# A change to a kernel

A Trainium2 kernel in Tile for eight cores. Each change is traced through the code before it is run; then its result is given, and at the end why.

## The inputs

From the reference program:

~~~python
D_MODEL = 2048
BATCH = 1
SEQ = 256
DEPTH = 1
CHUNK = 64
EPS = 1e-6
A_WIDTH = D_MODEL
A_GROUPS = 8
A_GROUP_W = A_WIDTH // A_GROUPS
A_BLOCK = 128
B_HEAD_DIM = 128
B_HEADS = D_MODEL // B_HEAD_DIM
KV_LATENT = D_MODEL // 4
IDX_HEADS = D_MODEL // 128
IDX_DIM = 64
TOPK_MAX = 256
Q_BLOCK = 128
D_FF = ((8 * D_MODEL + 3 * 256 - 1) // (3 * 256)) * 256
SPLIT_SIZES = (2 * A_WIDTH, B_HEADS * B_HEAD_DIM, KV_LATENT, IDX_HEADS * IDX_DIM, IDX_DIM, IDX_HEADS, 2 * D_MODEL)
N_IN = 2 * A_WIDTH + B_HEADS * B_HEAD_DIM + KV_LATENT + IDX_HEADS * IDX_DIM + IDX_DIM + IDX_HEADS + 2 * D_MODEL
kernel_name = "hybrid_gmlp_dsa_block"
_first_inputs = setup_float32
_narrow_inputs = setup_float32
~~~

The reference program's inputs, by name, type and shape, before any split over the cores:

~~~text
x: bfloat16 [1, 256, 2048]
norm1_g: bfloat16 [1, 2048]
w_in: bfloat16 [1, 2048, 11856]
a_ln_g: bfloat16 [1, 2048]
a_ln_b: bfloat16 [1, 2048]
a_w_s: bfloat16 [1, 8, 128, 128]
a_b_s: bfloat16 [1, 8, 128]
kv_norm_g: bfloat16 [1, 512]
w_uk: bfloat16 [1, 512, 16, 128]
w_uv: bfloat16 [1, 512, 16, 128]
w_oa: bfloat16 [1, 2048, 2048]
w_ob: bfloat16 [1, 2048, 2048]
w_out: bfloat16 [1, 2048, 2048]
norm2_g: bfloat16 [1, 2048]
w_ff_gate: bfloat16 [1, 2048, 5632]
w_ff_up: bfloat16 [1, 2048, 5632]
w_ff_down: bfloat16 [1, 5632, 2048]
final_g: bfloat16 [2048]
~~~

## The kernel

This version passes the check below.

~~~python
import numpy as np
import concourse.bass as bass
import concourse.tile as tile
from concourse import mybir
BF = mybir.dt.bfloat16
F32 = mybir.dt.float32
ACT = mybir.ActivationFunctionType
ALU = mybir.AluOpType
AX = mybir.AxisListType
PEE = mybir.EngineType.PE
PLE = mybir.EngineType.Pool
SPE = mybir.EngineType.SP
C8 = ("core_a", "core_b", "hbm")
NEG = -1.0e30
GONE = -3.0e38
G = [list(range(8))]
EPS = 1e-6
def input_shard_spec():
    return {
        "a_ln_g": (None, C8),
        "a_ln_b": (None, C8),
        "a_w_s": (None, C8, None, None),
        "a_b_s": (None, C8, None),
        "w_uk": (None, None, C8, None),
        "w_uv": (None, None, C8, None),
        "w_oa": (None, None, C8),
        "w_ob": (None, None, C8),
        "w_out": (None, None, C8),
        "norm2_g": (None, C8),
        "w_ff_gate": (None, None, C8),
        "w_ff_up": (None, None, C8),
        "w_ff_down": (None, None, C8),
        "final_g": (C8,),
    }
def _tables():
    t = np.zeros((128, 256), np.float32)
    for p in range(128):
        t[p, p] = 1.0
        t[p, 128 + p % 32] = 1.0
        for rt in range(4):
            half, h2 = rt // 2, rt % 2
            t[p, 160 + rt * 16 + 2 * (4 * half + p // 32) + h2] = 1.0
    adm = np.zeros((8, 32, 256), np.float32)
    key = np.arange(256) // 64
    for c in range(8):
        for i in range(32):
            pos = (i // 16) * 128 + c * 16 + i % 16
            adm[c, i] = np.where(key <= pos // 64, 0.0, NEG)
    return t, adm
def kernel(tc, ins, outs):
    nc = tc.nc
    import ml_dtypes
    t_np, adm_np = _tables()
    t_d = nc.inline_tensor(t_np.astype(ml_dtypes.bfloat16), name="tbl")
    adm_d = nc.inline_tensor(adm_np, name="admt")
    with (
        tc.sbuf_pool(name="const", bufs=1) as cp,
        tc.sbuf_pool(name="wts", bufs=1) as wp,
        tc.sbuf_pool(name="acts", bufs=1) as ap,
        tc.sbuf_pool(name="tmp", bufs=2) as tp,
        tc.psum_pool(name="ps", bufs=1) as pp,
    ):
        ea = ap.tile([128, 2, 2048], BF, name="ea")
        eb = ap.tile([128, 2, 8, 256], BF, name="eb")
        ec = ap.tile([128, 2, 8, 256], BF, name="ec")
        ed = ap.tile([128, 2, 8, 256], BF, name="ed")
        qi = cp.tile([128, 8, 32], F32, name="qi")
        kT = cp.tile([128, 8, 32], F32, name="kT")
        cT = cp.tile([128, 8, 128], BF, name="cT")
        vsa = cp.tile([128, 8, 2, 2], F32, name="vsa")
        bias = cp.tile([128, 2, 256], BF, name="bias")
        s_all9 = cp.tile([128, 9, 4], F32, name="s_all")
        hst9 = cp.tile([128, 9, 2], F32, name="hst")
        s_all, hst = s_all9[:, 0:8], hst9[:, 0:8]
        css = cp.tile([128, 8, 1], F32, name="css")
        pk_all = cp.tile([80, 8, 32], F32, name="pk_all")
        c_part = cp.tile([128, 4, 2, 128], BF, name="c_part")
        shared = [ea, eb, ec, ed, qi, kT, cT, vsa, bias, hst, s_all, css, pk_all]
        with tc.collective(replica_groups=G, shared_outs=[t[:] for t in shared], sems=38) as cc:
            with tc.manual_schedule(engines={PEE, PLE, SPE, mybir.EngineType.DVE, mybir.EngineType.Activation}):
                _body(tc, nc, ins, outs[0], cc, cp, wp, ap, tp, pp, shared, c_part, s_all9, hst9, t_d, adm_d)
def _body(tc, nc, ins, out, cc, cp, wp, ap, tp, pp, shared, c_part, s_all9, hst9, t_d, adm_d):
    V, S, PE, GP, SY = nc.vector, nc.scalar, nc.tensor, nc.gpsimd, nc.sync
    ea, eb, ec, ed, qi, kT, cT, vsa, bias, hst, s_all, css, pk_all = shared
    c_all = ec[:, 0].rearrange("p r t -> p (r t)")[:, 0:1024].rearrange("p (r t) -> p r t", r=8)
    x = ins["x"]
    wv = ins["w_in"][0].rearrange("(k p) n -> p k n", p=128)
    SYNC = mybir.DependencyInfo(mybir.DependencyClass.Sync, mybir.DependencyReason.DATA)
    sems = list(cc.sems)
    def exch(dst, src, pat, kind="repeat", **kw):
        sem = sems.pop(0)
        kw[kind] = pat
        inc = cc.remote_dma_broadcast_einops(dst, src, remote_sem=sem, **kw)
        cc.wait_inc(sem, inc, acquire=[dst])
    def gather(dst, src):
        exch(dst, src, "R p t -> S p R t")
    paced = []
    pace = [4]
    gate_on = None
    SCALE = 128.0 ** -0.5
    def ld(out, in_):
        d = SY.dma_start(out=out, in_=in_)
        if len(paced) >= pace[0]:
            tc.add_manual_dep(d.ins, paced[-pace[0]].ins.name, SYNC, reason="pace")
        elif gate_on is not None:
            tc.add_manual_dep(d.ins, gate_on.ins.name, SYNC, reason="behind the exchange")
        paced.append(d)
    w_g = wp.tile([128, 16, 704], BF, name="w_g")
    w_up = wp.tile([128, 16, 704], BF, name="w_up")
    xn = w_up[:].rearrange("p k n -> p (k n)")[:, 0:4096].rearrange("p (a d) -> p a d", a=2)
    xr = x[0].rearrange("(a p) d -> p a d", p=128)
    tblb = cp.tile([128, 256], BF, name="tblb")
    identb = tblb[:, 0:128]
    g1n = cp.tile([16, 128], BF, name="g1n")
    w_v = wp.tile([128, 16, 256], BF, name="w_v", tag="wbig", bufs=5)
    def x_chunk(c):
        SY.dma_start(out=xn[:, :, c * 512 : (c + 1) * 512], in_=xr[:, :, c * 512 : (c + 1) * 512])
    x_chunk(0)
    S.dma_start(out=g1n[:], in_=ins["norm1_g"][0].rearrange("(k p) -> k p", p=128))
    SY.dma_start(out=tblb[:], in_=t_d[:, :])
    x_chunk(1)
    x_chunk(2)
    x_chunk(3)
    zeros = w_g[:].rearrange("p k n -> p (k n)")[:, 0:512]
    V.memset(zeros, 0.0)
    V.memset(hst9[:, 8, :], EPS)
    V.memset(s_all9[:, 8, :], EPS)
    V.memset(s_all9[:, 8, 1:2], 0.0)
    V.memset(s_all9[:, 8, 3:4], 0.0)
    tiny = cp.tile([128, 1], F32, name="tiny")
    V.memset(tiny[:], 0.0)
    S.activation(out=tiny[:], in_=tiny[:], func=ACT.Gelu_apprx_tanh)
    pid = SY.partition_id()
    vpid = V.partition_id()
    w_kw = wp.tile([128, 2, 80], BF, name="w_kw")
    w_qi = wp.tile([128, 16, 128], BF, name="w_qi", tag="t4", bufs=2)
    w_ck = wp.tile([128, 2, 512], BF, name="w_ck", tag="t4", bufs=2)
    def halves(t, src, n=4):
        w = t.shape[1] // n
        for i in range(n):
            ld(t[:, i * w : (i + 1) * w, :], src[:, i * w : (i + 1) * w])
    def big(name):
        return wp.tile([128, 16, 256], BF, name=name, tag="wbig", bufs=5)
    def wbig(name, off):
        t = big(name)
        halves(t, wv[:, :, bass.ds(pid * 256 + off, 256)])
        return t
    def wsq(name, key):
        t = big(name)
        halves(t, ins[key][0].rearrange("(k p) n -> p k n", p=128))
        return t
    for c in range(4):
        ld(w_v[:, c * 4 : c * 4 + 4, :], wv[:, c * 4 : c * 4 + 4, bass.ds(pid * 256 + 2048, 256)])
    small = cp.tile([10, 128], BF, name="small")
    pace[0] = 6
    for c, (i, key) in enumerate(((0, "kv_norm_g"), (4, "norm2_g"), (6, "a_ln_g"), (8, "a_ln_b"))):
        ld(w_qi[:, c * 4 : c * 4 + 4, :], wv[:, c * 4 : c * 4 + 4, bass.ds(pid * 128 + 6656, 128)])
        src = ins[key][0].rearrange("(a p) -> a p", p=128)
        SY.dma_start(out=small[i : i + src.shape[0], :], in_=src)
    ld(w_kw[:], wv[:, bass.ds(pid * 2, 2), slice(7680, 7760)])
    ld(w_ck[:], wv[:, bass.ds(pid * 2, 2), slice(6144, 6656)])
    pace[0] = 4
    w_q = big("w_q")
    wsn = cp.tile([128, 128], BF, name="wsn")
    adm = cp.tile([32, 256], F32, name="adm_s")
    bs = cp.tile([128, 128], F32, name="bs")
    bsr = cp.tile([1, 128], BF, name="bsr")
    for c in range(4):
        ld(w_q[:, c * 4 : c * 4 + 4, :], wv[:, c * 4 : c * 4 + 4, bass.ds(pid * 256 + 4096, 256)])
        if c == 2:
            SY.dma_start(out=wsn[:], in_=ins["a_w_s"][0, 0])
        elif c == 3:
            SY.dma_start(out=adm[:], in_=adm_d[bass.ds(pid, 1), :, :].rearrange("a p k -> (a p) k"))
            SY.dma_start(out=bsr[:], in_=ins["a_b_s"][0, 0:1, :])
    identf_t = cp.tile([128, 224], F32, name="identf")
    identf = identf_t[:, 0:128]
    esel = identf_t[:, 128:160]
    hmask = identf_t[:, 160:224].rearrange("p (r h) -> p r h", r=4)
    onesf = cp.tile([128, 128], F32, name="onesf")
    V.memset(onesf[:], 1.0)
    onesw = cp.tile([128, 128], BF, name="onesw")
    V.memset(onesw[:], 1.0)
    onesb = onesw[:, 0:1]
    mhalf = cp.tile([128, 4], F32, name="mhalf")
    V.memset(mhalf[:], -0.5)
    GP.tensor_copy(out=identf_t[:], in_=tblb[:, 0:224])
    def acc(shape, name):
        return pp.tile(shape, F32, name=name, tag="acc", bufs=4)
    def ptr(shape, name, dt=BF):
        return pp.tile(shape, dt, name=name, tag="tr", bufs=2)
    def psm(shape, name, dt=F32):
        return pp.tile(shape, dt, name=name, tag="sm", bufs=2)
    def t1k(shape, name, dt=F32):
        return tp.tile(shape, dt, name=name, tag="t1k", bufs=6)
    def rsqrt_mean(dst, src):
        GP.tensor_tensor(out=dst, in0=src, in1=mhalf[:, 0 : src.shape[-1]], op=ALU.pow)
    def rsqrt(dst, src, scale):
        n = src.shape[-1]
        t = tp.tile([src.shape[0], n], F32, name="rs_t")
        V.tensor_scalar(out=t[:], in0=src, scalar1=scale, scalar2=EPS, op0=ALU.mult, op1=ALU.add)
        GP.tensor_tensor(out=dst, in0=t[:], in1=mhalf[0 : src.shape[0], 0:n], op=ALU.pow)
    def bcast_hl(nat, on_act=False):
        hi = tp.tile([128, 2], BF, name="bc_h")
        E = GP if on_act else V
        E.tensor_copy(out=hi[:], in_=nat[:])
        hl = tp.tile([128, 2, 2], F32, name="bc_hl")
        E.tensor_copy(out=hl[:, 0], in_=hi[:])
        E.tensor_tensor(out=hl[:, 1], in0=nat[:], in1=hi[:], op=ALU.subtract)
        d = t1k([128, 2, 2, 128], "bc_e", BF)
        for i in range(2):
            for a in range(2):
                if on_act:
                    S.activation(out=d[:, i, a, :], in_=identb, func=ACT.Copy, scale=hl[:, i, a : a + 1])
                else:
                    V.tensor_scalar(out=d[:, i, a, :], in0=identb, scalar1=hl[:, i, a : a + 1], scalar2=None, op0=ALU.mult)
        return d
    def bcast_hl_mm(d, name, on_act=False):
        ps = psm([128, 2, 128], "bc_ps")
        for i in range(2):
            PE.matmul(ps[:].rearrange("p a t -> p (a t)"), onesw[:], d[:, i].rearrange("p a t -> p (a t)"), start=(i == 0), stop=(i == 1))
        r = cp.tile([128, 2, 128], F32, name=name)
        (S.copy if on_act else V.tensor_copy)(out=r[:], in_=ps[:])
        return r
    pwarm = acc([128, 512], "pwarm")
    def warm(n):
        for _ in range(n):
            PE.matmul(pwarm[:], zeros[:, 0:128], zeros, start=True, stop=True)
    warm(5)
    PE.matmul(pwarm[:, 0:256], zeros[:, 0:128], zeros[:, 0:256], start=True, stop=True)
    pg1 = ptr([128, 16], "pg1")
    PE.transpose(pg1[:], g1n[:], identb[0:16, 0:16])
    g1f = cp.tile([128, 16], F32, name="g1f")
    V.tensor_copy(out=g1f[:], in_=pg1[:])
    xh = ap.tile([128, 16, 256], BF, name="xh")
    xl = eb[:].rearrange("p a r t -> p (a r) t")
    junk = tp.tile([128, 256], BF, name="junk", bufs=1)
    pq = acc([128, 256], "pq")
    pqv = pq[:].rearrange("p (s a t) -> p s a t", s=8, a=2)
    def qi_mm(src, k, start, stop):
        PE.matmul(pqv, w_qi[:, k, :], src[:, k, :].rearrange("p (a s t) -> p s a t", a=2, s=8), start=start, stop=stop)
    vg = cp.tile([128, 2, 256], F32, name="vg", tag="C2", bufs=1)
    vst = cp.tile([128, 2, 2], F32, name="vst")
    ss = cp.tile([128, 2], F32, name="ss")
    rsx = cp.tile([128, 2], F32, name="rsx")
    pts = []
    pvs = [acc([128, 256], "pv") for _ in range(2)]
    def lo(k):
        V.scalar_tensor_tensor(out=xl[:, k, :], in0=pts[k // 4][:, k % 4, :], scalar=g1f[:, k : k + 1], in1=xh[:, k, :], op0=ALU.mult, op1=ALU.subtract)
    def v_mm(c):
        for tt in range(2):
            for k in range(c * 4, c * 4 + 4):
                PE.matmul(pvs[tt][:], xh[:, k, tt * 128 : (tt + 1) * 128], w_v[:, k, :], start=(k == 0), stop=(k == 15))
    for c in range(4):
        pt = (ptr if c % 2 else psm)([128, 4, 256], "pt", BF)
        for k4 in range(4):
            for tt in range(2):
                k = c * 4 + k4
                PE.transpose(pt[:, k4, tt * 128 : (tt + 1) * 128], xn[:, tt, k * 128 : (k + 1) * 128], identb)
        pts.append(pt)
        for k in range(c * 4, c * 4 + 4):
            if c == 3 or c == 0:
                V.tensor_scalar(out=xh[:, k, :], in0=pt[:, k % 4, :], scalar1=g1f[:, k : k + 1], scalar2=None, op0=ALU.mult)
            else:
                S.activation(out=xh[:, k, :], in_=pt[:, k % 4, :], func=ACT.Copy, scale=g1f[:, k : k + 1])
        for k in (range(4), (4,), (), range(5, 16))[c]:
            lo(k)
        if c == 3:
            v_mm(0)
    v_mm(1)
    v_mm(2)
    v_mm(3)
    for tt in range(2):
        S.activation(out=ed[:, 0].rearrange("p r t -> p (r t)"), in_=xn[:, tt, :], func=ACT.Square, accum_out=ss[:, tt : tt + 1])
    rs_t = tp.tile([128, 2], F32, name="rs_t")
    V.tensor_scalar(out=rs_t[:], in0=ss[:], scalar1=1.0 / 2048, scalar2=EPS, op0=ALU.mult, op1=ALU.add)
    rsqrt_mean(rsx[:], rs_t[:])
    xc = tp.tile([128, 2, 2, 256], BF, name="xc", tag="gu")
    V.tensor_copy(out=xc[:, 0], in_=xh[:, bass.ds(vpid * 2, 2), :])
    V.tensor_copy(out=xc[:, 1], in_=xl[:, bass.ds(vpid * 2, 2), :])
    pk = psm([80, 256], "pk")
    for k in range(16):
        qi_mm(xh, k, k == 0, False)
    for k in range(8):
        qi_mm(xl, k, False, False)
    for i in range(2):
        for k in range(2):
            PE.matmul(pk[:], w_kw[:, k, :], xc[:, i, k, :], start=(i == 0 and k == 0), stop=(i == 1 and k == 1))
    pk_own = t1k([80, 8, 2, 16], "pk_own")
    pk_copy = V.tensor_copy(out=pk_own[:], in_=pk[:].rearrange("p (a s t) -> p s a t", a=2, s=8))
    exch(pk_all[:], pk_own[:].rearrange("p s a t -> p s (a t)"), "R p S t -> S p R t", kind="rearrange")
    rxd = bcast_hl(rsx)
    for m in range(2):
        pcp = ptr([128, 2, 256], "pcp", F32)
        for i in range(2):
            for k in range(2):
                PE.matmul(pcp[:, i, :], w_ck[:, k, (2 * m + i) * 128 : (2 * m + i + 1) * 128], xc[:, 0, k, :], start=(k == 0), stop=(k == 1))
        (S.copy if m == 0 else V.tensor_copy)(out=c_part[:, 2 * m : 2 * m + 2], in_=pcp[:].rearrange("p i (b t) -> p i b t", b=2))
    for k in range(8, 16):
        qi_mm(xl, k, False, k == 15)
    rxb = bcast_hl_mm(rxd, "rxb", on_act=True)
    for tt in range(2):
        S.activation(out=vg[:, tt, :], in_=pvs[tt][:], func=ACT.Gelu_apprx_tanh, scale=rsx[:, tt : tt + 1], accum_out=vst[:, 0, tt : tt + 1])
    for tt in range(2):
        S.activation(out=ed[:, 0, 0, :], in_=vg[:, tt, :], func=ACT.Square, accum_out=vst[:, 1, tt : tt + 1])
    kT_own = cp.tile([128, 32], F32, name="kT_own")
    k_copy = V.tensor_reduce(out=kT_own[0:64, :], in_=pk_all[0:64].rearrange("p r t -> p t r"), axis=AX.X, op=ALU.add)
    qi_own = t1k([128, 8, 32], "qi_own")
    V.tensor_copy(out=qi_own[:].rearrange("p s t -> p (s t)"), in_=pq[:])
    gather(kT[0:64], kT_own[0:64])
    exch(qi[:], qi_own[:], "R p S t -> S p R t", kind="rearrange")
    exch(c_all, c_part[:].rearrange("p r b t -> p (r b) t"), "R p S t -> S p R t", kind="rearrange")
    gather(vsa[:].rearrange("p r a s -> p r (a s)"), vst[:].rearrange("p a s -> p (a s)"))
    wix = cp.tile([16, 4, 32], F32, name="wix")
    V.tensor_reduce(out=wix[:, 0, :], in_=pk_all[64:80].rearrange("p r t -> p t r"), axis=AX.X, op=ALU.add)
    V.tensor_copy(out=wix[:, 1:4, :], in_=wix[:, 0:1, :].to_broadcast([16, 3, 32]))
    xo = cp.tile([128, 2, 256], BF, name="xo")
    V.tensor_copy(out=xo[:], in_=xn[:, :, bass.ds(vpid * 256, 256)])
    qT = cp.tile([128, 2, 256], BF, name="qT")
    pqq = acc([128, 2, 256], "pqq")
    def q_mm(n, ks):
        for k in ks:
            PE.matmul(pqq[:, n, :], w_q[:, k, n * 128 : (n + 1) * 128], xh[:, k, :], start=(k == 0), stop=(k == 15))
    q_mm(0, range(16))
    rxf = rxb[:].rearrange("p a t -> p (a t)")
    nsr = cp.tile([128, 2], F32, name="nsr")
    V.tensor_scalar(out=nsr[:], in0=rsx[:], scalar1=-SCALE, scalar2=None, op0=ALU.mult)
    psr = cp.tile([128, 2], F32, name="psr")
    V.tensor_scalar(out=psr[:], in0=rsx[:], scalar1=SCALE, scalar2=None, op0=ALU.mult)
    rxc = cp.tile([128, 128], F32, name="rxc")
    V.tensor_copy(out=rxc[:], in_=rxf[:, bass.ds((vpid % 2) * 128, 128)])
    gt = [cp.tile([128, 2, 256], BF, name=f"g{nm}") for nm in "ab"]
    pgt = [None, None]
    def gate_mm(i, n, ks=range(16)):
        if n == 0 and ks[0] == 0:
            pgt[i] = acc([128, 2, 256], "pg")
        w = (w_ga, w_gb)[i]
        for k in ks:
            PE.matmul(pgt[i][:, n, :], w[:, k, n * 128 : (n + 1) * 128], xh[:, k, :], start=(k == 0), stop=(k == 15))
    def gate_act(i):
        gs = tp.tile([128, 2, 256], F32, name="gu")
        V.tensor_tensor(out=gs[:], in0=pgt[i][:], in1=rxf.unsqueeze(1).to_broadcast([128, 2, 256]), op=ALU.mult)
        th = tp.tile([128, 2, 256], BF, name="th", bufs=1)
        S.activation(out=th[:], in_=gs[:], func=ACT.Tanh, scale=0.5)
        V.tensor_scalar(out=gt[i][:], in0=th[:], scalar1=0.5, scalar2=0.5, op0=ALU.mult, op1=ALU.add)
    psm_w = psm([128, 16], "psm_w")
    PE.matmul(psm_w[:], wix[:].rearrange("p r t -> p (r t)"), identf[0:16, 0:16], start=True, stop=True)
    kTs = cp.tile([128, 2, 8, 16], F32, name="kTs")
    for half in range(2):
        V.tensor_tensor(
            out=kTs[half * 64 : half * 64 + 64].rearrange("p a r t -> p r a t"),
            in0=kT[0:64].rearrange("p r (a t) -> p r a t", a=2),
            in1=rxb[0:64].rearrange("p a (r t) -> p r a t", r=8),
            op=ALU.mult,
        )
    wm = cp.tile([128, 4, 16], F32, name="wm")
    V.tensor_tensor(out=wm[:], in0=hmask, in1=psm_w[:].unsqueeze(1).to_broadcast([128, 4, 16]), op=ALU.mult)
    wrt = cp.tile([128, 4], F32, name="wrt")
    V.tensor_reduce(out=wrt[:], in_=wm[:], axis=AX.X, op=ALU.add)
    pws = ptr([128, 128], "pws")
    PE.transpose(pws[:], wsn[:], identb)
    psml = ptr([128, 10], "psml")
    PE.transpose(psml[:], small[:], identb[0:10, 0:10])
    wsT = cp.tile([128, 128], BF, name="wsT")
    S.copy(out=wsT[:], in_=pws[:])
    GP.memset(wsT[64:128, 0:64], 0.0)
    kvg = cp.tile([128, 10], F32, name="kvg")
    S.copy(out=kvg[:], in_=psml[:])
    rl = None
    for hh2 in range(2):
        for half in range(2):
            pl = (acc if rl is None or hh2 == 0 else psm)([128, 256], "pl")
            pr = slice(hh2 * 64, (hh2 + 1) * 64)
            PE.matmul(pl[:], qi[pr, half * 4 : (half + 1) * 4, :].rearrange("p r t -> p (r t)"), kTs[pr].rearrange("p a r t -> p (a r t)"), start=True, stop=True)
            rt = half * 2 + hh2
            if rt == 3:
                c_sum = tp.tile([128, 4, 128], F32, name="gu")
                GP.tensor_tensor(out=c_sum[:], in0=c_all[:, 0:4], in1=c_all[:, 4:8], op=ALU.add)
                GP.tensor_tensor(out=c_sum[:, 0:2], in0=c_sum[:, 0:2], in1=c_sum[:, 2:4], op=ALU.add)
                GP.tensor_tensor(out=c_sum[:, 0], in0=c_sum[:, 0], in1=c_sum[:, 1], op=ALU.add)
                c_own = cp.tile([128, 128], BF, name="c_own")
                c_done = GP.tensor_tensor(out=c_own[:], in0=c_sum[:, 0], in1=rxc[:], op=ALU.mult)
                gather(cT[:], c_own[:])
            rn = tp.tile([128, 256], F32, name="rl", bufs=2)
            if rl is None:
                V.tensor_scalar(out=rn[:], in0=pl[:], scalar1=0.0, scalar2=wrt[:, rt : rt + 1], op0=ALU.max, op1=ALU.mult)
            else:
                re_ = t1k([128, 256], "re_")
                S.activation(out=re_[:], in_=pl[:], func=ACT.Relu)
                V.scalar_tensor_tensor(out=rn[:], in0=re_[:], scalar=wrt[:, rt : rt + 1], in1=rl[:], op0=ALU.mult, op1=ALU.add)
            rl = rn
    pwb = ptr([128, 2, 128], "pwb", F32)
    PE.matmul(pwb[:, 0], onesw[:], wsT[:], start=True, stop=True)
    PE.matmul(pwb[:, 1], onesw[0:1, :], bsr[:], start=True, stop=True)
    lnr = cp.tile([128, 2, 128], F32, name="lnr")
    for n in range(2):
        S.activation(out=lnr[:, n, :], in_=pwb[:, 0], func=ACT.Copy, scale=kvg[:, 8 + n : 9 + n])
    S.copy(out=bs[:], in_=pwb[:, 1])
    GP.tensor_tensor(out=lnr[:], in0=lnr[:], in1=bs[:].unsqueeze(1).to_broadcast([128, 2, 128]), op=ALU.add)
    w_u = big("w_u")
    uw = wv[:, :, bass.ds(pid * 256, 256)]
    gate_on = pk_copy
    paced.clear()
    halves(w_u[:, 0:8, :], uw[:, 0:8], 2)
    gate_on = k_copy
    paced.clear()
    halves(w_u[:, 8:16, :], uw[:, 8:16], 2)
    w_uk = wp.tile([128, 4, 2, 128], BF, name="w_uk")
    ld(w_uk[:], ins["w_uk"][0].rearrange("(k p) h d -> p k h d", p=128))
    w_uv = wp.tile([128, 4, 256], BF, name="w_uv")
    ld(w_uv[:], ins["w_uv"][0].rearrange("(k p) h d -> p k (h d)", p=128))
    w_ga = big("w_ga")
    gav = wv[:, :, bass.ds(pid * 256 + 7760, 256)]
    fg = cp.tile([128, 256], BF, name="fg")
    SY.dma_start(out=fg[:], in_=ins["final_g"][:].unsqueeze(0).to_broadcast([128, 256]))
    halves(w_ga[:, 0:4], gav[:, 0:4], 1)
    gate_on = c_done
    paced.clear()
    halves(w_ga[:, 4:16], gav[:, 4:16], 3)
    w_gb = wbig("w_gb", 9808)
    w_oa = wsq("w_oa_s", "w_oa")
    w_ob = big("w_ob_s")
    obv = ins["w_ob"][0].rearrange("(k p) n -> p k n", p=128)
    halves(w_ob[:, 0:4], obv[:, 0:4], 1)
    q_mm(1, range(16))
    def topk(n, between=None):
        nonlocal sc, tk
        for i in range(n):
            m8 = tp.tile([32, 8], F32, name="m8")
            tk = V.max(out=m8[:], in_=sc[:])
            if i == 0 and between is not None:
                between()
            sn = tp.tile([32, 256], F32, name="sn")
            V.match_replace(out=sn[:], in_to_replace=m8[:], in_values=sc[:], imm_value=GONE)
            sc = sn
    tk = None
    sc = cp.tile([32, 256], F32, name="sc")
    pu = acc([128, 2, 256], "pu")
    for n in range(2):
        for k in range(16):
            PE.matmul(pu[:, n, :], w_u[:, k, n * 128 : (n + 1) * 128], xh[:, k, :], start=(k == 0), stop=(k == 15))
            if n == 0 and k == 0:
                psc = psm([32, 256], "psc")
                PE.matmul(psc[:], esel, rl[:], start=True, stop=True)
                c_sq = cp.tile([128, 128], BF, name="c_sq")
                S.activation(out=c_sq[:], in_=c_own[:], func=ACT.Square)
                pcs = psm([128, 1], "pcs")
                PE.matmul(pcs[:], c_sq[:], onesb, start=True, stop=True)
                css_own = cp.tile([128, 1], F32, name="css_own")
                S.copy(out=css_own[:], in_=pcs[:])
                gather(css[:], css_own[:])
                S.copy(out=qT[:], in_=pqq[:])
                V.tensor_tensor(out=sc[:], in0=psc[:], in1=adm[:], op=ALU.add)
                vs4 = cp.tile([128, 4], F32, name="vs4")
                topk(1, lambda: V.tensor_reduce(out=vs4[:], in_=vsa[:].rearrange("p r a s -> p (a s) r"), axis=AX.X, op=ALU.add))
    mv = cp.tile([128, 4], F32, name="mv")
    GP.tensor_scalar(out=mv[:], in0=vs4[:], scalar1=1.0 / 2048, scalar2=None, op0=ALU.mult)
    msq = cp.tile([128, 2], F32, name="msq")
    GP.tensor_tensor(out=msq[:], in0=mv[:, 0:2], in1=mv[:, 0:2], op=ALU.mult)
    var = cp.tile([128, 2], F32, name="var")
    GP.tensor_tensor(out=var[:], in0=mv[:, 2:4], in1=msq[:], op=ALU.subtract)
    vare = cp.tile([128, 2], F32, name="vare")
    GP.tensor_scalar(out=vare[:], in0=var[:], scalar1=0.0, scalar2=EPS, op0=ALU.max, op1=ALU.add)
    rsv = cp.tile([128, 2], F32, name="rsv")
    GP.tensor_tensor(out=rsv[:], in0=vare[:], in1=mhalf[:, 0:2], op=ALU.pow)
    mr = cp.tile([128, 2], F32, name="mr")
    GP.tensor_tensor(out=mr[:], in0=mv[:, 0:2], in1=rsv[:], op=ALU.mult)
    nmv = cp.tile([128, 2], F32, name="nmv")
    GP.tensor_scalar(out=nmv[:], in0=mr[:], scalar1=-1.0, scalar2=None, op0=ALU.mult)
    cTf = cT[:].rearrange("p (k a) t -> p k (a t)", a=2)
    cg = ec[:, 1, 4:8, :]
    for k in range(4):
        S.activation(out=cg[:, k, :], in_=cTf[:, k, :], func=ACT.Copy, scale=kvg[:, k : k + 1])
    vn = cp.tile([128, 2, 256], BF, name="vn")
    us = tp.tile([128, 2, 256], F32, name="gu")
    for tt in range(2):
        S.activation(out=vn[:, tt, :], in_=vg[:, tt, :], func=ACT.Identity, scale=rsv[:, tt : tt + 1], bias=nmv[:, tt : tt + 1])
    uc = tp.tile([128, 2, 256], F32, name="gu")
    S.copy(out=uc[:], in_=pu[:])
    gate_mm(0, 0, range(8))
    pkh = acc([128, 2, 256], "pkh")
    for h in range(2):
        for k in range(4):
            PE.matmul(pkh[:, h, :], w_uk[:, k, h, :], cg[:, k, :], start=(k == 0), stop=(k == 3))
    pvh = acc([128, 2, 256], "pvh")
    for a in range(2):
        for k in range(4):
            PE.matmul(pvh[:, a, :], cg[:, k, a * 128 : (a + 1) * 128], w_uv[:, k, :], start=(k == 0), stop=(k == 3))
    topk(3)
    csum = cp.tile([128, 2], F32, name="csum")
    topk(1, lambda: V.tensor_reduce(out=csum[:], in_=css[:].rearrange("p (k a) s -> p a (k s)", a=2), axis=AX.X, op=ALU.add))
    rsc = cp.tile([128, 2], F32, name="rsc")
    cse = cp.tile([128, 2], F32, name="cse")
    GP.tensor_scalar(out=cse[:], in0=csum[:], scalar1=1.0 / 512, scalar2=EPS, op0=ALU.mult, op1=ALU.add)
    rsqrt_mean(rsc[:], cse[:])
    rcd = bcast_hl(rsc, on_act=True)
    GP.tensor_tensor(out=us[:], in0=uc[:], in1=rxf.unsqueeze(1).to_broadcast([128, 2, 256]), op=ALU.mult)
    gate_mm(0, 0, range(8, 12))
    rcb = bcast_hl_mm(rcd, "rcb", on_act=True)
    vh = cp.tile([128, 2, 256], BF, name="vh")
    uT = cp.tile([128, 2, 256], F32, name="uT", tag="D2", bufs=1)
    topk(2)
    for a in range(2):
        S.activation(out=vh[:, a, :], in_=pvh[:, a, :], func=ACT.Copy, scale=rsc[:, a : a + 1])
    S.activation(out=uT[:], in_=us[:], func=ACT.Gelu_apprx_tanh)
    S.activation(out=tiny[:], in_=tiny[:], func=ACT.Exp)
    gate_mm(0, 0, range(12, 16))
    topk(1)
    w_gu = wp.tile([128, 16, 128], BF, name="w_gu", tag="t4", bufs=2)
    b0 = cp.tile([32, 256], F32, name="b0")
    gate_on = V.tensor_scalar(out=b0[:], in0=sc[:], scalar1=-2.0e38, scalar2=NEG, op0=ALU.is_gt, op1=ALU.mult)
    paced.clear()
    halves(w_ob[:, 4:16], obv[:, 4:16], 3)
    w_out = big("w_out_s")
    outv = ins["w_out"][0].rearrange("(k p) n -> p k n", p=128)
    halves(w_out[:, 0:4], outv[:, 0:4], 1)
    gv = ins["w_ff_gate"][0].rearrange("(k p) n -> p k n", p=128)
    uv_ = ins["w_ff_up"][0].rearrange("(k p) n -> p k n", p=128)
    b_own = cp.tile([32, 256], BF, name="b_own")
    V.tensor_tensor(out=b_own[:], in0=b0[:], in1=adm[:], op=ALU.add)
    exch(bias[:], b_own[:], "R (a t) s -> S (R t) a s", sizes={"a": 2})
    khT = cp.tile([128, 2, 256], BF, name="khT")
    V.tensor_tensor(out=khT[:], in0=pkh[:], in1=rcb[:].rearrange("p a t -> p (a t)").unsqueeze(1).to_broadcast([128, 2, 256]), op=ALU.mult)
    ya_own = cp.tile([128, 512], BF, name="ya_own")
    gate_mm(0, 1, range(8))
    psv = ptr([128, 2, 2, 128], "psv", F32)
    for n in range(2):
        for tt in range(2):
            PE.matmul(psv[:, n, tt, :], vn[:, tt, n * 128 : (n + 1) * 128], wsT[:], start=True, stop=True)
    sv = cp.tile([128, 4, 128], F32, name="sv", tag="B2", bufs=1)
    for n in range(2):
        V.scalar_tensor_tensor(out=sv[:, 2 * n : 2 * n + 2, :], in0=psv[:, n], scalar=kvg[:, 6 + n : 7 + n], in1=lnr[:, n, :].unsqueeze(1).to_broadcast([128, 2, 128]), op0=ALU.mult, op1=ALU.add)
    gate_mm(0, 1, range(8, 12))
    pats, sms, pes, pbs = [], [], [], []
    sbs = wp.tile([128, 2, 2, 256], F32, name="sbs", tag="t4", bufs=2)
    for tt in range(2):
        nk = 128 * (tt + 1)
        pat = acc([128, 2, 256], "pat")
        for h in range(2):
            PE.matmul(pat[:, h, 0:nk], qT[:, h, tt * 128 : (tt + 1) * 128], khT[:, h, 0:nk], start=True, stop=True)
        pats.append(pat)
    for tt in range(2):
        nk = 128 * (tt + 1)
        pat = pats[tt]
        mx = tp.tile([128, 2], F32, name="mx")
        sb = sbs[:, tt]
        for h in range(2):
            V.tensor_tensor_reduce(out=sb[:, h, 0:nk], in0=pat[:, h, 0:nk], in1=bias[:, tt, 0:nk], scale=1.0, scalar=GONE, op0=ALU.add, op1=ALU.max, accum_out=mx[:, h : h + 1])
        nm = tp.tile([128, 2], F32, name="nm")
        for h in range(2):
            V.tensor_scalar(out=nm[:, h : h + 1], in0=mx[:, h : h + 1], scalar1=nsr[:, tt : tt + 1], scalar2=None, op0=ALU.mult)
        sm = tp.tile([128, 2], F32, name="sm_")
        pe_ = t1k([128, 2, 256], "pe_", BF)
        for h in range(2):
            S.activation(out=pe_[:, h, 0:nk], in_=sb[:, h, 0:nk], func=ACT.Exp, bias=nm[:, h : h + 1], scale=psr[:, tt : tt + 1], accum_out=sm[:, h : h + 1])
        sms.append(sm)
        pes.append(pe_)
    GP.tensor_tensor(out=ya_own[:], in0=sv[:].rearrange("p a t -> p (a t)"), in1=uT[:].rearrange("p a t -> p (a t)"), op=ALU.mult)
    ya = ea[:].rearrange("p a d -> p (a d)").rearrange("p (r t) -> p r t", r=8)
    gather(ya, ya_own[:])
    for tt in range(2):
        nk = 128 * (tt + 1)
        ri = tp.tile([128, 2], F32, name="ri")
        V.reciprocal(out=ri[:], in_=sms[tt][:])
        for h in range(2):
            pb = tp.tile([128, 256], BF, name="pb", bufs=4)
            V.tensor_scalar(out=pb[:, 0:nk], in0=pes[tt][:, h, 0:nk], scalar1=ri[:, h : h + 1], scalar2=None, op0=ALU.mult)
            pbs.append(pb)
    def p_transpose(tt):
        pT = ptr([128, 2, 2, 128], "pT")
        for h in range(2):
            for a in range(tt + 1):
                PE.transpose(pT[:, h, a, :], pbs[tt * 2 + h][:, a * 128 : (a + 1) * 128], identb)
        pTs = tp.tile([128, 2, 2, 128], BF, name="pTs")
        near = V.tensor_copy(out=pTs[:, :, 0 : tt + 1, :], in_=pT[:, :, 0 : tt + 1, :])
        return pTs, near
    def attend(tt, pTs):
        py = psm([128, 2, 128], "py")
        for h in range(2):
            for a in range(tt + 1):
                PE.matmul(py[:, h, :], vh[:, a, h * 128 : (h + 1) * 128], pTs[:, h, a, :], start=(a == 0), stop=(a == tt))
        yb_own = tp.tile([128, 2, 128], BF, name="yb_own")
        S.copy(out=yb_own[:], in_=py[:])
        gather(eb[:, tt], yb_own[:].rearrange("p n t -> p (n t)"))
    gate_mm(0, 1, range(12, 16))
    gate_mm(1, 0, range(14))
    pxo = psm([128, 2, 256], "pxo", BF)
    for n in range(2):
        for tt in range(2):
            PE.transpose(pxo[:, n, tt * 128 : (tt + 1) * 128], xo[:, tt, n * 128 : (n + 1) * 128], identb)
    xoT = cp.tile([128, 2, 256], BF, name="xoT")
    S.copy(out=xoT[:], in_=pxo[:])
    pT0, _ = p_transpose(0)
    gate_mm(1, 0, range(14, 16))
    gate_mm(1, 1, range(4))
    pT1, gate_on = p_transpose(1)
    paced.clear()
    halves(w_out[:, 4:16], outv[:, 4:16], 3)
    halves(w_g[:, 0:4, 0:256], gv[:, 0:4, 0:256], 1)
    def u01(i):
        ld(w_up[:, i * 4 : i * 4 + 4, 0:256], uv_[:, i * 4 : i * 4 + 4, 0:256])
    attend(0, pT0)
    gate_mm(1, 1, range(4, 8))
    attend(1, pT1)
    gate_mm(1, 1, range(8, 16))
    gate_act(0)
    gate_act(1)
    yav = ya.rearrange("p r (n a t) -> p r n a t", n=2, a=2)
    yv = eb[:].rearrange("p a r (n t) -> p a r n t", n=2)
    mv_ = ec[:].rearrange("p a r (n t) -> p a r n t", n=2)
    hv = ed[:].rearrange("p a r (n t) -> p a r n t", n=2)
    av = cp.tile([128, 2, 256], F32, name="av", tag="C2", bufs=1)
    xg = cp.tile([128, 2, 256], F32, name="xg", tag="B2", bufs=1)
    for o in range(2):
        V.tensor_scalar(out=xg[:, o, :], in0=xoT[:, o, :], scalar1=kvg[:, 4 + o : 5 + o], scalar2=None, op0=ALU.mult)
    hT = cp.tile([128, 2, 256], F32, name="hT", tag="D2", bufs=1)
    hnat = cp.tile([128, 2, 256], F32, name="hnat")
    hst_own = cp.tile([128, 2], F32, name="hst_own")
    def square_mm(name, w, rhs):
        p = acc([128, 2, 128], name)
        for o in range(2):
            for k in range(16):
                PE.matmul(p[:, o, :], w[:, k, o * 128 : (o + 1) * 128], rhs(k // 2, k % 2), start=(k == 0), stop=(k == 15))
        return p
    def split_mm(name, w, rhs, interleave):
        ps = [acc([128, 128], f"{name}{o}") for o in range(2)]
        order = [(n, o) for n in range(2) for o in range(2)] if interleave else [(n, o) for o in range(2) for n in range(2)]
        for n, o in order:
            for r in range(8):
                PE.matmul(ps[o][:], w[:, 2 * r + n, o * 128 : (o + 1) * 128], rhs(r, n), start=(n == 0 and r == 0), stop=(n == 1 and r == 7))
        return ps
    def mix(tt):
        ts = slice(tt * 128, (tt + 1) * 128)
        pa = square_mm("pa", w_oa, lambda r, n: yav[:, r, n, tt, :])
        V.tensor_tensor(out=av[:, :, ts], in0=pa[:], in1=gt[0][:, :, ts], op=ALU.mult)
        bm = t1k([128, 2, 128], "bm")
        m_own = tp.tile([128, 2, 128], BF, name="m_own")
        if tt == 0:
            pb_ = square_mm("pb_", w_ob, lambda r, n: yv[:, tt, r, n, :])
            near = V.tensor_tensor(out=bm[:], in0=pb_[:], in1=gt[1][:, :, ts], op=ALU.mult)
            V.tensor_tensor(out=m_own[:], in0=bm[:], in1=av[:, :, ts], op=ALU.add)
            gather(ec[:, tt], m_own[:].rearrange("p n t -> p (n t)"))
            return near
        pbs_ = split_mm("pb_", w_ob, lambda r, n: yv[:, tt, r, n, :], False)
        for o in range(2):
            near = V.tensor_tensor(out=bm[:, o], in0=pbs_[o][:], in1=gt[1][:, o, ts], op=ALU.mult)
            V.tensor_tensor(out=m_own[:, o], in0=bm[:, o], in1=av[:, o, ts], op=ALU.add)
            gather(mv_[:, tt, :, o, :], m_own[:, o])
        return near
    def project(tt):
        ts = slice(tt * 128, (tt + 1) * 128)
        hg_own = tp.tile([128, 2, 128], BF, name="hg_own")
        ph = split_mm("ph", w_out, lambda r, n: mv_[:, tt, r, n, :], tt == 1)
        for o in range(2):
            near = V.scalar_tensor_tensor(out=hg_own[:, o, :], in0=ph[o][:], scalar=kvg[:, 4 + o : 5 + o], in1=xg[:, o, ts], op0=ALU.mult, op1=ALU.add)
            gather(hv[:, tt, :, o, :], hg_own[:, o, :])
        for o in range(2):
            V.tensor_tensor(out=hT[:, o, ts], in0=ph[o][:], in1=xoT[:, o, ts], op=ALU.add)
        return near
    def h_rows(tt):
        phn = psm([128, 256], "phn")
        for n in range(2):
            tr = PE.transpose(phn[:, n * 128 : (n + 1) * 128], hT[:, n, tt * 128 : (tt + 1) * 128], identf)
        S.activation(out=junk[:], in_=phn[:], func=ACT.Square, scale=2048**-0.5, accum_out=hst_own[:, tt : tt + 1])
        V.tensor_copy(out=hnat[:, tt, :], in_=phn[:])
        return tr
    gate_on = mix(0)
    paced.clear()
    halves(w_g[:, 4:12, 0:256], gv[:, 4:12, 0:256], 2)
    gate_on = mix(1)
    paced.clear()
    halves(w_g[:, 12:16, 0:256], gv[:, 12:16, 0:256], 1)
    u01(0)
    gate_on = project(0)
    paced.clear()
    u01(1)
    gate_on = project(1)
    paced.clear()
    u01(2)
    u01(3)
    h_rows(0)
    fbuf = [ea[:, 0], ea[:, 1], eb[:, 0], eb[:, 1], ec[:, 0], ec[:, 1]]
    fbuf = [f.rearrange("p (r t) -> p r t", r=8) if i < 2 else f for i, f in enumerate(fbuf)]
    sgs = {}
    def ffn_mm(ps, w, cs, tts=None, in_order=False):
        for tt in (None,) if tts is None else tts:
            for i in range(16):
                n, r = (i % 2, i // 2) if tts is None or in_order else (i // 8, i % 8)
                rhs = hv[:, :, r, n, :] if tt is None else hv[:, tt, r, n, :]
                dst = ps.rearrange("p (a t) -> p a t", a=2)
                PE.matmul(dst if tt is None else dst[:, tt, :], w[:, 2 * r + n, cs], rhs, start=(i == 0), stop=(i == 15))
    def gate_silu(j, ps):
        gs = t1k([128, 256], "gs")
        V.tensor_tensor(out=gs[:], in0=ps, in1=rhf, op=ALU.mult)
        sg = tp.tile([128, 256], F32, name="sg", bufs=4)
        S.activation(out=sg[:], in_=gs[:], func=ACT.Silu)
        V.tensor_tensor(out=sg[:], in0=sg[:], in1=rhf, op=ALU.mult)
        sgs[j] = sg
    fo = [None]
    def up_mul(j, ps):
        f_own = tp.tile([128, 256], BF, name="f_own", tag="f_own", bufs=4)
        fo[0] = V.tensor_tensor(out=f_own[:], in0=ps, in1=sgs[j][:], op=ALU.mult)
        gather(fbuf[j], f_own[:])
    def cols(j):
        return slice(j * 128, (j + 1) * 128)
    first = [(acc([128, 256], f"p{nm}{j}"), w, j) for nm, w in (("g", w_g), ("u", w_up)) for j in range(2)]
    for p, w, j in first[0:2]:
        ffn_mm(p[:], w, cols(j), (0,))
    gate_on = h_rows(1)
    S.activation(out=tiny[:], in_=tiny[:], func=ACT.Silu)
    gather(hst[:], hst_own[:])
    paced.clear()
    wdn = ins["w_ff_down"][0].rearrange("(r f) n -> r f n", r=8)
    w_dp = [wp.tile([128, 2, 8, 256], BF, name=f"w_dp{j}", tag="wbig", bufs=5) for j in range(3)]
    w_d = [w_dp[j // 2][:, j % 2] for j in range(5)]
    w_dr = w_dp[2][:, 1, 0:4]
    def last_rows(i):
        SY.dma_start(out=w_dp[2][i * 16 : (i + 1) * 16, 1, 0:4, :], in_=wdn[i, 640:704, :].rearrange("(c p) n -> p c n", p=16))
    halves(w_g[:, :, 256:704], gv[:, :, 256:704])
    for k in range(4):
        ld(w_up[:, k * 4 : k * 4 + 4, 256:704], uv_[:, k * 4 : k * 4 + 4, 256:704])
        last_rows(k)
    pace[0] = 6
    for j in range(4):
        halves(w_d[j], wdn[:, j * 128 : (j + 1) * 128, :].rearrange("r p n -> p r n"), 2)
        last_rows(4 + j)
    pace[0] = 4
    hss = cp.tile([128, 2], F32, name="hss")
    V.tensor_reduce(out=hss[:], in_=hst9[:].rearrange("p r a -> p a r"), axis=AX.X, op=ALU.add)
    rsh = cp.tile([128, 2], F32, name="rsh")
    rsqrt_mean(rsh[:], hss[:])
    rhd = bcast_hl(rsh)
    for p, w, j in first[0:2]:
        ffn_mm(p[:], w, cols(j), (1,))
    ffn_mm(first[2][0][:], w_up, cols(0), (0, 1), True)
    ffn_mm(first[3][0][:], w_up, cols(1), (0,))
    rhf = bcast_hl_mm(rhd, "rhb")[:].rearrange("p a t -> p (a t)")
    for p, w, j in first[0:2]:
        gate_silu(j, p[:])
    ffn_mm(first[3][0][:], w_up, cols(1), (1,))
    for p, w, j in first[2:4]:
        up_mul(j, p[:])
    for j in range(2, 5):
        p = acc([128, 256], "pg")
        ffn_mm(p[:], w_g, cols(j))
        gate_silu(j, p[:])
    for i, w in enumerate((w_g, w_up)):
        V.tensor_copy(out=w_gu[:, :, i * 64 : (i + 1) * 64], in_=w[:, :, 640:704])
    for j in range(2, 5):
        p = acc([128, 256], "pu")
        ffn_mm(p[:], w_up, cols(j))
        up_mul(j, p[:])
        if j == 3:
            gate_on = fo[0]
            paced.clear()
            halves(w_d[4], wdn[:, 512:640, :].rearrange("r p n -> p r n"), 2)
    p = acc([128, 256], "pgu")
    ffn_mm(p[:], w_gu, slice(0, 128))
    f_own = tp.tile([128, 256], BF, name="f_own", tag="f_own", bufs=4)
    gu = tp.tile([128, 2, 256], F32, name="gu")
    sg = tp.tile([128, 256], F32, name="sg", bufs=4)
    V.tensor_tensor(out=gu[0:64, 0, :], in0=p[0:64, :], in1=rhf[0:64, :], op=ALU.mult)
    S.activation(out=sg[0:64, :], in_=gu[0:64, 0, :], func=ACT.Silu)
    V.tensor_tensor(out=gu[0:64, 1, :], in0=p[64:128, :], in1=rhf[64:128, :], op=ALU.mult)
    V.tensor_tensor(out=f_own[0:64, :], in0=sg[0:64, :], in1=gu[0:64, 1, :], op=ALU.mult)
    f5 = fbuf[5][:, 0:4, :]
    exch(f5, f_own[0:64, :], "R (c p) t -> S (R p) c t", sizes={"c": 4})
    pd0 = [acc([128, 128], f"pd0{h}") for h in range(2)]
    pd1 = [acc([128, 128], f"pd1{h}") for h in range(2)]
    def down(dst, tt, cs, js):
        for j in js:
            for r in range(8 if j < 5 else 4):
                PE.matmul(dst, fbuf[j][:, r, tt * 128 : (tt + 1) * 128], w_d[j][:, r, cs] if j < 5 else w_dr[:, r, cs], start=(j == 0 and r == 0), stop=(j == 5 and r == 3))
    halves_ = [slice(0, 128), slice(128, 256)]
    quarters = [(pd0[0], 0, 0), (pd0[1], 0, 1), (pd1[0], 1, 0), (pd1[1], 1, 1)]
    for p_, tt, h in quarters:
        down(p_[:], tt, halves_[h], range(2))
    for p_, tt, h in quarters[0:3]:
        down(p_[:], tt, halves_[h], range(2, 4))
    down(pd1[1][:], 1, halves_[1], range(2, 3))
    for h in range(2):
        down(pd0[h][:], 0, halves_[h], range(4, 6))
    down(pd1[0][:], 1, halves_[0], range(4, 6))
    down(pd1[1][:], 1, halves_[1], range(3, 6))
    s_own = cp.tile([128, 4], F32, name="s_own")
    def tail(i, ps, tt, cs):
        n = cs.stop - cs.start
        h2 = t1k([128, 256], "h2")[:, 0:n]
        V.tensor_tensor(out=h2, in0=ps, in1=hnat[:, tt, cs], op=ALU.add)
        o_own = tp.tile([128, 256], BF, name="o_own", tag="f_own", bufs=4)
        V.tensor_tensor_reduce(out=junk[:, 0:n], in0=h2, in1=h2, scale=1.0 / 2048, scalar=0.0, op0=ALU.mult, op1=ALU.add, accum_out=s_own[:, i : i + 1])
        V.tensor_tensor(out=o_own[:, 0:n], in0=h2, in1=fg[:, cs], op=ALU.mult)
        if i % 2:
            gather(s_all[:, :, i - 1 : i + 1], s_own[:, i - 1 : i + 1])
        gather(ed[:, tt, :, cs], o_own[:, 0:n])
    def scale(i, n):
        so = tp.tile([128, 1], F32, name="so")
        V.tensor_reduce(out=so[:], in_=s_all9[:, :, i : i + n], axis=AX.XY, op=ALU.add)
        rf = tp.tile([128, 1], F32, name="rf")
        rsqrt_mean(rf[:], so[:])
        return rf
    def store(tt, rf):
        res = xh[:].rearrange("p (a k) t -> p a (k t)", a=2)[:, tt, :]
        for a, b, on_act in ((0, 512, True), (512, 2048, False)) if tt == 0 else ((0, 512, False), (512, 1472, False), (1472, 2048, True)):
            o_ = ed[:, tt].rearrange("p r t -> p (r t)")[:, a:b]
            if on_act:
                S.activation(out=res[:, a:b], in_=o_, func=ACT.Copy, scale=rf[:])
            else:
                V.tensor_scalar(out=res[:, a:b], in0=o_, scalar1=rf[:], scalar2=None, op0=ALU.mult)
            (S if on_act else SY).dma_start(out=out[0, tt * 128 : (tt + 1) * 128, a:b], in_=res[:, a:b])
    tail(0, pd0[0][:], 0, halves_[0])
    tail(1, pd0[1][:], 0, halves_[1])
    tail(2, pd1[0][:], 1, halves_[0])
    rf0 = scale(0, 2)
    tail(3, pd1[1][:], 1, halves_[1])
    store(0, rf0)
    rf1 = scale(2, 2)
    store(1, rf1)
~~~

## The check

Each version is built for the chip and then run in the instruction-level simulator with its race detector on. The run must end, and the outputs must be finite and agree with the reference within bounds. A version can fail by a data race, a semaphore race, a deadlock, NaN or inf, wrong values, a read of memory that it has not written, or a refusal by the build. The simulator fills memory that was never written with NaN and refuses most reads of bytes that still belong to an earlier tile. Tile gives a tile its slot at its first write; tiles of one tag take their slots in the order in which the code first writes them, while other ready work may be reordered; a deadlock over slots is found when the kernel is built. The race detector takes semaphore waits and drains, with what follows from them, as order. Queue order serves between TensorE's matmuls and transposes, except in the row-tile case below; on another engine it does not order a compute instruction's write after an earlier compute instruction's read, whatever the distance. It also counts as data races, when nothing orders them, two engines on one PSUM bank and 32-partition quadrant, reads included; two matmuls from different row tiles of one tiling mode into one bank and quadrant; and two Pool instructions in which different Q7 cores both read or both write the same 16 partitions, the cores being counted from each operand's start partition. A wait on an engine's compute instruction covers its earlier compute instructions. Most reads of SBUF or PSUM bytes last written under another tensor's name are refused, padding included.

## Change 1, to the kernel above

~~~diff
--- before.py
+++ after.py
@@ -766,13 +766,22 @@
     exch(f5, f_own[0:64, :], "R (c p) t -> S (R p) c t", sizes={"c": 4})
     pd0 = [acc([128, 128], f"pd0{h}") for h in range(2)]
     pd1 = [acc([128, 128], f"pd1{h}") for h in range(2)]
+    hhl = cp.tile([128, 2, 2, 128], BF, name="hhl")
+    for tt in range(2):
+        V.tensor_copy(out=hhl[:, tt, 0], in_=hnat[:, tt, 128:256])
+        V.tensor_tensor(out=hhl[:, tt, 1], in0=hnat[:, tt, 128:256], in1=hhl[:, tt, 0], op=ALU.subtract)
+    def residual(dst, tt):
+        for i in range(2):
+            PE.matmul(dst, identb, hhl[:, tt, i], start=(i == 0), stop=False)
     def down(dst, tt, cs, js):
         for j in js:
             for r in range(8 if j < 5 else 4):
-                PE.matmul(dst, fbuf[j][:, r, tt * 128 : (tt + 1) * 128], w_d[j][:, r, cs] if j < 5 else w_dr[:, r, cs], start=(j == 0 and r == 0), stop=(j == 5 and r == 3))
+                PE.matmul(dst, fbuf[j][:, r, tt * 128 : (tt + 1) * 128], w_d[j][:, r, cs] if j < 5 else w_dr[:, r, cs], start=(j == 0 and r == 0 and cs.start == 0), stop=(j == 5 and r == 3))
     halves_ = [slice(0, 128), slice(128, 256)]
     quarters = [(pd0[0], 0, 0), (pd0[1], 0, 1), (pd1[0], 1, 0), (pd1[1], 1, 1)]
     for p_, tt, h in quarters:
+        if h:
+            residual(p_[:], tt)
         down(p_[:], tt, halves_[h], range(2))
     for p_, tt, h in quarters[0:3]:
         down(p_[:], tt, halves_[h], range(2, 4))
@@ -784,8 +793,10 @@
     s_own = cp.tile([128, 4], F32, name="s_own")
     def tail(i, ps, tt, cs):
         n = cs.stop - cs.start
-        h2 = t1k([128, 256], "h2")[:, 0:n]
-        V.tensor_tensor(out=h2, in0=ps, in1=hnat[:, tt, cs], op=ALU.add)
+        h2 = ps
+        if i % 2 == 0:
+            h2 = t1k([128, 256], "h2")[:, 0:n]
+            V.tensor_tensor(out=h2, in0=ps, in1=hnat[:, tt, cs], op=ALU.add)
         o_own = tp.tile([128, 256], BF, name="o_own", tag="f_own", bufs=4)
         V.tensor_tensor_reduce(out=junk[:, 0:n], in0=h2, in1=h2, scale=1.0 / 2048, scalar=0.0, op0=ALU.mult, op1=ALU.add, accum_out=s_own[:, i : i + 1])
         V.tensor_tensor(out=o_own[:, 0:n], in0=h2, in1=fg[:, cs], op=ALU.mult)
~~~

### Trace

1. The diff, hunk by hunk.
 - New tile `hhl`, [128, 2, 2, 128] BF, in `cp` (bufs=1): 2·2·128·2 = 1024 bytes per partition. Four Vector writes fill it from `hnat[:, tt, 128:256]`.
 - New `residual(dst, tt)`: two TensorE matmuls, stationary `identb`, moving `hhl[:, tt, i]`, `start=(i == 0)`, `stop=False`.
 - `down`: `start` gains `and cs.start == 0`.
 - The first quarter loop calls `residual` for h = 1, that is for `pd0[1]` and `pd1[1]`.
 - `tail`: for odd i, `h2 = ps` (a PSUM view) replaces the t1k tile and the add of `hnat`.
 - No semaphore, PSUM tag or exchange changes.

2. Space: does 1024 bytes fit? The sum is close to the limit, so it is added in bytes.
 - wts: w_g and w_up 45056, wbig 5·8192 = 40960, w_kw 320, t4 8192, w_uk and w_uv 4096. Total 98624.
 - acts: four exchange tiles 32768 and xh 8192. Total 40960.
 - tmp: t1k 6144, gu 4096, sg 4096, junk 512, th 1024; rl, sn, pb, pTs and f_own 2048 each = 10240; yb_own, m_own and hg_own 3072; small tiles padded to 32 bytes 640. Total 29824.
 - const: the sum of all tiles with 32-byte padding is 42016 before the change.
 - The sum before is 211424. The Trainium skill's SBUF page gives 224 − 16 = about 208 KiB, which is 212992. After the change the sum is 212448, leaving a few hundred bytes. On this count it fits.

3. Who writes `hhl` before PE reads it? `V.tensor_copy(out=hhl[:, tt, 0], ...)` writes the bf16 high part, then `V.tensor_tensor(out=hhl[:, tt, 1], in0=hnat..., in1=hhl[:, tt, 0], op=ALU.subtract)` writes the low part. Both run for tt = 0 and 1, so all 512 elements are written. `hnat[:, tt, :]` was written in `h_rows(0)` and `h_rows(1)` by `V.tensor_copy(out=hnat[:, tt, :], in_=phn[:])`, under its own name. The dependent Vector read of `hhl[:, tt, 0]` is a tracked read-after-write, for which Tile generates the wait. Both SBUF inputs start at partition 0, so the quadrant hazard does not arise. The write and read order closes.

4. Is the residual value right? A matmul gives `lhsT.T @ rhs`; `identb` is `tblb[:, 0:128]`, which holds `t[p, p] = 1.0`. The product is therefore `hhl[:, tt, i]`, [128 tokens, 128 columns]. `hnat` rows are tokens, since `h_rows` transposes `hT`. `down` uses `fbuf[j][:, r, tt*128:...]` as stationary, so its output rows are tokens of the same tt, and `halves_[1]` is columns 128 to 256, the slice taken. High plus low in bf16 leaves an error of roughly 2^-17 relative. Layout and precision close.

5. Accumulation flags, traced per quarter.
 - `pd0[0]`: no residual; j = 0, r = 0, cs.start = 0 gives start=True.
 - `pd0[1]`: residual i = 0 with start=True clears its bank's bits and overwrites; i = 1 adds. `down` at j = 0, r = 0 has cs.start = 128, hence start=False, and adds onto the residual. The middle trips j = 2..4 are start=False. The last, j = 5, r = 3, has stop=True.
 - `pd1[0]` follows `pd0[0]`, and `pd1[1]` follows `pd0[1]`.
 Could one start clear another's open group? The four tiles come from tag acc, bufs=4, and PSUM tiles are padded to a bank each, so every zero region is its own. TensorE writes are in program order. This closes, with no doubled or missing residual: odd tails no longer add `hnat`, even tails still do.

6. Deadlock: the first residual makes PE wait for four Vector writes queued after `f_own`. Those wait only on `hnat` and earlier Vector work. `pd0` and `pd1` need earlier acc tiles released by Vector, as before. `h2` allocations in t1k fall from four to two, with bufs=6. No cycle is visible.

7. The odd `tail`, i = 1, with `ps = pd0[1][:]` and `h2 = ps`:
 `V.tensor_tensor_reduce(out=junk[:, 0:n], in0=h2, in1=h2, ...)` now has in0 and in1 both in PSUM. Is that operand pair legal for Vector? The Trainium skill's PSUM page states that a VectorE instruction may take at most one tensor input from PSUM; given two, trn2 reads the second as zeros and reports no error. Its exceptions are pointer scalars and the inputs of the match-value pairs. This instruction is neither, and both being the same address is not an exception.
 The product is therefore h·0 = 0, summed from `scalar=0.0`: `s_own[:, 1]` = 0. At i = 3, `s_own[:, 3]` = 0 likewise.

8. Consequence: `gather(s_all[:, :, i - 1 : i + 1], s_own[:, i - 1 : i + 1])` sends a true sum for the even half and 0 for the odd half, from all eight cores. `scale(0, 2)` adds 8·2 values plus the EPS row, so the mean square covers 1024 of 2048 columns. With halves of similar energy the result is about half, and `pow` −0.5 gives `rf` about 1.41 times too large. `scale(2, 2)` does the same for tt = 1. Both stores multiply every output by that factor. The numbers stay finite, since the even half is positive and EPS is present.

9. The other odd-tail operation, `V.tensor_tensor(out=o_own[:, 0:n], in0=h2, in1=fg[:, cs], op=ALU.mult)`, has one PSUM input and one SBUF input; it is legal and correct. `pd0[1]` and `pd1[1]` are read only after their last matmul, through Tile's tracked dependency, and no other engine reads those banks at that point. No bank conflict appears.

10. Weighing: space fits narrowly, flags and layout hold, and waits follow tracked tiles. The one fault is the squared reduction with two PSUM inputs, met on every schedule in both odd tails. Whether the builder has a refusal of its own is not shown; the rule's text says that no error is reported and zeros are read. The forecast is finite outputs scaled by roughly √2 against the reference, with a build refusal as the second possibility.

Verdict before the run: it gives wrong values (chance of passing: 9 in 100).

### Result

The version was refused by the build.

~~~text
AssertionError: custom_op TENSOR_TENSOR_REDUCE: in0 and in1 are both PSUM; copy one to SBUF first
~~~

## Trying a fix

Step 7 found it: TENSOR_TENSOR_REDUCE with in0 and in1 both PSUM is the odd `tail` reduction, where `h2 = ps`. Squaring on ScalarE needs only one PSUM input, as in `h_rows`; copying to SBUF first would put back a Vector pass that the change removed.

~~~diff
--- before.py
+++ after.py
@@ -799,5 +799,8 @@
             V.tensor_tensor(out=h2, in0=ps, in1=hnat[:, tt, cs], op=ALU.add)
         o_own = tp.tile([128, 256], BF, name="o_own", tag="f_own", bufs=4)
-        V.tensor_tensor_reduce(out=junk[:, 0:n], in0=h2, in1=h2, scale=1.0 / 2048, scalar=0.0, op0=ALU.mult, op1=ALU.add, accum_out=s_own[:, i : i + 1])
+        if i % 2:
+            S.activation(out=junk[:, 0:n], in_=h2, func=ACT.Square, scale=2048**-0.5, accum_out=s_own[:, i : i + 1])
+        else:
+            V.tensor_tensor_reduce(out=junk[:, 0:n], in0=h2, in1=h2, scale=1.0 / 2048, scalar=0.0, op0=ALU.mult, op1=ALU.add, accum_out=s_own[:, i : i + 1])
         V.tensor_tensor(out=o_own[:, 0:n], in0=h2, in1=fg[:, cs], op=ALU.mult)
         if i % 2:
~~~

The odd sums become single-input squares with the same 1/2048 factor, and the even tails keep SBUF inputs. ScalarE and Vector now both read an odd quarter's bank and share `junk`; Tile orders both pairs, as for `phn` in `h_rows`. No space is added, so the counted 212448 bytes stay a few hundred below the limit of about 208 KiB. That narrow margin, not yet shown by a build, is the main risk left, and a small one. Chance of passing: 88 in 100.

The patched version passed the check.

The run confirms that the build accepts the patched odd tails and that the values agree, though not on a chip; `hhl` fits. The patch cures the fault and keeps the residual matmuls. It gives up the two odd squared sums staying on Vector: ScalarE now shares each odd bank and `junk` with it. "would put back a Vector pass" holds only for a Vector copy; `S.copy` could do it. No other place needs mending.

## Why change 1 failed

The deciding rule is the builder's own: it refuses this reduction when both tensor inputs are PSUM, the same view twice included. The Trainium skill's PSUM page gives the same limit for the chip, at most one VectorE tensor input from PSUM. Before the change every `tail` first added `hnat` into an SBUF tile `h2`, so the reduction had no PSUM input at all.

On a chip. The build refuses this version, so no program exists and nothing reaches a chip.

The trace in hindsight. Step 7 found the right line and the right rule, but went straight to its effect on the chip. Step 10 took "no error is reported" as bearing on the build, while the page says it of the chips. Steps 8 and 10 then built a wrong-values forecast on it, with "a build refusal as the second possibility". The check lists a refusal by the build among the ways to fail, both operands are visibly PSUM when the instruction is built, and the build comes before any run. The builder's assertion was not printed before the result, but the pair `in0=h2, in1=h2` with `h2 = ps` was enough to rank a refusal first.

Step 2 gives its const total without terms; added up from the printed `cp` tiles with the 32-byte padding it is 42016 bytes, so a narrow margin of a few hundred bytes stands. Step 6 speaks of four Vector writes before the first residual; `residual(pd0[1][:], 0)` reads only `hhl[:, 0]`, which two of them fill, and no cycle arises either way. The patch adds no tile and the patched version, with `hhl`, passed, so space did not decide. The trace named no second fault.

To carry over. When a change turns an SBUF temporary into a PSUM view, check every Vector instruction that reads it for two PSUM tensor inputs, the same view used twice included. Rank a build refusal above wrong values when the illegal pair is visible at build time.
